# A change to a kernel

A Trainium2 kernel in raw Bass for eight cores. Each change is traced through the code before it is run; then its result is given, and at the end why.

## The inputs

From the reference program:

~~~python
D_MODEL = 2048
BATCH = 4
SEQ = 2048
DEPTH = 1
DEC_BATCH = 128
DEC_SEQ = 8
PAST_LEN = 16384
CHUNK = 128
A_GROUPS = 4
A_GROUP_DIM = 256
A_WIDTH = A_GROUPS * A_GROUP_DIM
R_HEADS = 8
R_QK_DIM = 128
R_V_DIM = 256
R_QK_WIDTH = R_HEADS * R_QK_DIM
R_V_WIDTH = R_HEADS * R_V_DIM
R_CHUNK = 128
N_MEM = 256
M_HEADS = 4
M_HEAD_DIM = 256
M_WIDTH = M_HEADS * M_HEAD_DIM
N_BRANCH = 3
D_FF = -(-8 * D_MODEL // (3 * 256)) * 256
ALPHA = (2.0 * DEPTH) ** 0.25
BETA = (8.0 * DEPTH) ** -0.25
ROPE_BASE = 10000.0
LN_EPS = 1e-5
OFF_AU = N_BRANCH * D_MODEL
OFF_AV = OFF_AU + A_WIDTH
OFF_RQ = OFF_AV + A_WIDTH
OFF_RK = OFF_RQ + R_QK_WIDTH
OFF_RV = OFF_RK + R_QK_WIDTH
OFF_RG = OFF_RV + R_V_WIDTH
OFF_MQ = OFF_RG + R_V_WIDTH
IN_WIDTH = OFF_MQ + M_WIDTH
def setup_inputs(seed: int = 0) -> dict:
    key = jax.random.key(seed)
    ks = jax.random.split(key, 32)
    f32 = jnp.float32
    def nrm(k, shape, scale):
        return jax.random.normal(k, shape, f32) * scale
    L = DEPTH
    return {
        'x_prompt': nrm(ks[0], (BATCH, SEQ, D_MODEL), 1.0),
        'x_sample': nrm(ks[1], (DEC_BATCH, DEC_SEQ, D_MODEL), 1.0),
        'mem_prompt': nrm(ks[2], (BATCH, N_MEM, D_MODEL), 1.0),
        'state_ret': nrm(ks[3], (L, DEC_BATCH, R_HEADS, R_QK_DIM, R_V_DIM), 0.1),
        'cache_mem_k': nrm(ks[4], (L, DEC_BATCH, N_MEM, M_HEADS, M_HEAD_DIM), 1.0),
        'cache_mem_v': nrm(ks[5], (L, DEC_BATCH, N_MEM, M_HEADS, M_HEAD_DIM), 1.0),
        'w_in': nrm(ks[6], (L, D_MODEL, IN_WIDTH), D_MODEL ** -0.5),
        'sgu_ln_g': 1.0 + nrm(ks[7], (L, A_GROUPS, A_GROUP_DIM), 0.02),
        'sgu_ln_b': nrm(ks[8], (L, A_GROUPS, A_GROUP_DIM), 0.02),
        'sgu_w': nrm(ks[9], (L, A_GROUPS, CHUNK, CHUNK), CHUNK ** -0.5),
        'sgu_b': 1.0 + nrm(ks[10], (L, A_GROUPS, CHUNK), 0.02),
        'w_proj_a': nrm(ks[11], (L, A_WIDTH, D_MODEL), BETA * A_WIDTH ** -0.5),
        'ret_gn_g': 1.0 + nrm(ks[12], (L, R_V_WIDTH), 0.02),
        'w_proj_b': nrm(ks[13], (L, R_V_WIDTH, D_MODEL), BETA * R_V_WIDTH ** -0.5),
        'w_mem_k': nrm(ks[14], (L, D_MODEL, M_WIDTH), D_MODEL ** -0.5),
        'w_mem_v': nrm(ks[15], (L, D_MODEL, M_WIDTH), D_MODEL ** -0.5),
        'w_proj_c': nrm(ks[16], (L, M_WIDTH, D_MODEL), BETA * M_WIDTH ** -0.5),
        'w_out': nrm(ks[17], (L, D_MODEL, D_MODEL), BETA * D_MODEL ** -0.5),
        'ln1_g': 1.0 + nrm(ks[18], (L, D_MODEL), 0.02),
        'ln1_b': nrm(ks[19], (L, D_MODEL), 0.02),
        'w_ffn_gate': nrm(ks[20], (L, D_MODEL, D_FF), D_MODEL ** -0.5),
        'w_ffn_up': nrm(ks[21], (L, D_MODEL, D_FF), D_MODEL ** -0.5),
        'w_ffn_down': nrm(ks[22], (L, D_FF, D_MODEL), BETA * D_FF ** -0.5),
        'ln2_g': 1.0 + nrm(ks[23], (L, D_MODEL), 0.02),
        'ln2_b': nrm(ks[24], (L, D_MODEL), 0.02),
    }
~~~

## The kernel

This version passes the check below. Parts that the changes do not touch are left out, as marked.

~~~python
import contextlib
import math
import numpy as np
import concourse.bass as bass
import concourse.mybir as mybir
from concourse.bass_utils import run_bass_kernel_spmd
F32 = mybir.dt.float32
BF16 = mybir.dt.bfloat16
AF = mybir.ActivationFunctionType
ALU = mybir.AluOpType
AX = mybir.AxisListType
D = 2048
NPRE = 8
NOWN = 8
NT = NOWN + 1
# ... lines 16 to 26 left out
EPS = 1e-5
ARENA_WORDS = 53200
TG = [(0, 512), (512, 512), (1024, 128)]
class Signal:
# ... lines 31 to 38 left out
    def now(self):
        return self.sem, self.n
class Banks:
    def __init__(self, tiles, ids, where, held):
        self.tiles, self.ids, self.where, self.held, self.i = tiles, ids, where, held, 0
    def take(self, t, what, key, freed):
        b = self.ids[self.i % len(self.ids)]
        self.i += 1
        if b in self.held:
            signal, at = self.held[b]
            t.wait_ge(*signal[at])
        self.held[b] = freed
        self.where[(what,) + key] = b
        return self.tiles[b]
def build_program(counts, where):
    nc = bass.Bass("TRN2", target_bir_lowering=False)
    def din(name, shape):
        return nc.dram_tensor(name, list(shape), F32, kind="ExternalInput").ap()
    def dout(name, shape):
        return nc.dram_tensor(name, list(shape), F32, kind="ExternalOutput").ap()
# ... lines 59 to 63 left out
    state = din("state", [8, 128, 16, 256])
# ... lines 65 to 67 left out
    w_av = din("w_av", [128, 16, 1024])
# ... lines 69 to 74 left out
    w_fd = din("w_fd", [11, 4, 128, 4, 512])
    sgu_wT = din("sgu_wT", [128, 2, 4, 128])
    sgu_bb = din("sgu_bb", [1, 2 * 4 * 128])
# ... lines 78 to 84 stand in the diff
    st_p = dout("st_p", [8, 128, 256])
    mk_o = dout("mk_o", [256, 1024])
    mv_o = dout("mv_o", [256, 1024])
    st_s = dout("st_s", [8, 128, 16, 256])
# ... lines 89 to 93 left out
    with contextlib.ExitStack() as es:
        arena = es.enter_context(nc.sbuf_tensor("arena", [128, ARENA_WORDS], F32))[:, :]
        ps = [es.enter_context(nc.psum_tensor("ps%d" % i, [128, 512], F32))[:, :] for i in range(8)]
        held = {}
        def sig(name, by=1):
            return Signal(es.enter_context(nc.semaphore(name)), counts.setdefault(name, {}), by)
        def landing(name, n=1):
            return [sig("%s_in%d" % (name, i), 16) for i in range(n)]
        def banks(ids):
            return Banks(ps, ids, where, held)
        def bank(what, *key):
            return ps[where.get((what,) + key, 0)]
        def f32(a, n):
# ... lines 107 to 114 stand in the diff
        X0, B0_, T0, R0 = 1264, 10480, 19696, 21744
        xT = bf(X0, 9216).rearrange("p (i k n) -> p i k n", i=NT, k=16)
        bT = bf(B0_, 9216).rearrange("p (k n) -> p k n", k=16)
        Tall = f32(T0, 2048).rearrange("p (h e) -> p h e", h=8)
# ... lines 119 to 122 left out
        kf0 = [f32(q0 + i * 128, 128) for i in range(2)]
        t10, t20 = f32(q0 + 256, 128), f32(q0 + 384, 128)
# ... lines 125 to 168 stand in the diff
        vp = bf(34544, 1024).rearrange("p (t n) -> p t n", t=2)
        memT = bf(37616, 2048).rearrange("p (k m) -> p k m", k=16)
# ... lines 171 to 198 left out
        cs_in, cb_in, cfp_in, cfo_in = (sig(n, 16) for n in ("cs_in", "cb_in", "cfp_in", "cfo_in"))
        xp_in, xo_in = landing("xp", NPRE), landing("xo", NT)
        wkv_in = landing("wkv", 2)
# ... lines 202 to 213 stand in the diff
            sig(n) for n in ("va_mm", "z_mm", "u_mm", "va_act", "u_act", "a_dve"))
        mem_in, wkp_in, mst_out, wq_in = sig("mem_in", 16), landing("wkp", 2), landing("mst", 2), landing("wq", 3)
        c_pe, c_act, c_dve = sig("c_pe"), sig("c_act"), sig("c_dve")
# ... lines 217 to 219 left out
        m_pe, m_act, m_dve = sig("m_pe"), sig("m_act"), sig("m_dve")
        ln_in, wo_in, xres_in = sig("ln_in", 16), landing("wo", 4), landing("xres", 3)
        o_pe, o_act, o_dve, o_pool, y_out = sig("o_pe"), sig("o_act"), sig("o_dve"), sig("o_pool"), sig("y_out", 16)
# ... lines 223 to 242 stand in the diff
            held.clear()
            ring = banks(range(8))
# ... lines 245 to 249 left out
            ring_a, ring_d = banks(range(4)), banks(range(4, 8))
            pre_items = [(h, i) for h in range(8) for i in range(NPRE)]
            for step in range(len(pre_items) + 1):
# ... lines 253 to 263 left out
                if step:
# ... lines 265 to 267 left out
                    p = ring_d.take(t, "d0", (h, i), (t0_up, (h, i)))
# ... lines 269 to 309 stand in the diff
                if it:
                    (h, i), j = it, nth(*it)
                    t.wait_ge(*b_dve["sm", h, i])
                    t.wait_ge(*v_ev[it])
                    p = ring_o.take(t, "o", it, (b_dve, ("on",) + it))
                    t.matmul(p[:, 0:256], scm[j % 3], v_b[j % 5], start=True, stop=False)
# ... lines 316 to 343 stand in the diff
                    i = step
                    for n in range(2):
                        p = ring.take(t, "va", (i, n), (va_act, ("g", i, n)))
# ... lines 347 to 350 left out
                if step:
# ... lines 352 to 355 left out
                    for hf in range(2):
# ... lines 357 to 361 left out
                        x.then_inc(*z_mm(i, hf))
# ... lines 363 to 495 left out
        def act_program(a):
            def copy(dst, src):
                return a.activation(dst, src, AF.Copy)
            a.wait_ge(*cs_in[0])
            for j in range(64):
# ... lines 501 to 504 left out
                a.activation(kf0[j % 2], bank("kv0", h, i)[:, 0:128], AF.Copy, scale=kscale[:, h:h + 1]).then_inc(*kf0_ev(h, i))
                if j >= 3:
                    a.wait_ge(*d0_mm[(j - 3) // 8, (j - 3) % 8])
                copy(vb0[j % 3], bank("kv0", h, i)[:, 128:384]).then_inc(*vb0_ev(h, i))
            a.wait_ge(*t0_up[7, 7])
            def cast_state(h, i):
                c = h * 8 + i
# ... lines 512 to 576 stand in the diff
                    if i >= 2:
                        a.wait_ge(*va_act["vb", i - 2])
                    a.activation(vg[i % 2][:, n * 512:(n + 1) * 512], bank("va", i, n), AF.Gelu_apprx_tanh).then_inc(*va_act("g", i, n))
                a.wait_ge(*a_dve["var", i])
                a.activation(atm, atm, AF.Sqrt).then_inc(*va_act("sq", i))
# ... lines 582 to 584 left out
                copy(vlb[i % 3], vg[i % 2]).then_inc(*va_act("vb", i))
            for c in range(8):
                for gi, (o, n) in enumerate(TG):
# ... lines 588 to 591 left out
                    a.activation(ug[j % 2][:, 0:n], bank("u", c, gi)[:, 0:n], AF.Gelu_apprx_tanh).then_inc(*u_act(c, gi))
            a.wait_ge(*a_dve["a", 7, 2])
            for j in range(4):
                for mt in range(2):
# ... lines 596 to 598 left out
                    copy(mst[j % 2][:, mt, :], bank("mkv", j, mt)).then_inc(*c_act("ms", j, mt))
# ... lines 600 to 671 left out
        def dve_program(v):
            step_ = vstep
            def rotary(dst, src, nqk, cos, sin, t1, t2, signal, *key):
                cs_ = cos.to_broadcast([128, nqk, 128])
                sa = sin[:, :, 0:64].to_broadcast([128, nqk, 64])
                sb = sin[:, :, 64:128].to_broadcast([128, nqk, 64])
                v.tensor_tensor(t1, src, cs_, ALU.mult)
                v.tensor_tensor(t2[:, :, 0:64], src[:, :, 64:128], sa, ALU.mult)
                v.tensor_tensor(t2[:, :, 64:128], src[:, :, 0:64], sb, ALU.mult).then_inc(*step_())
                v.wait_ge(*step_.now())
                v.tensor_tensor(dst, t1, t2, ALU.add).then_inc(*signal(*key))
            v.memset(Tall, 0.0).then_inc(*step_())
            v.wait_ge(*step_.now())
            v.wait_ge(*cfp_in["s"])
            one = lambda x: x.rearrange("p (j d) -> p j d", j=1)
            for step in range(65):
# ... lines 688 to 696 left out
                if step:
# ... lines 698 to 701 left out
                    v.scalar_tensor_tensor(Tall[:, h, :], Tall[:, h, :], decay(h, 128), bank("d0", h, i)[:, 0:256],
                                           ALU.mult, ALU.add).then_inc(*t0_up(h, i))
# ... lines 704 to 733 stand in the diff
                    v.wait_ge(*sc_mm[it])
                    if j >= 3:
# ... lines 736 to 798 stand in the diff
                                ).then_inc(*a_dve(*(("wsb",) if w else ("wsb0",))))
            for step in range(NT + 1):
                if step < NT:
# ... lines 802 to 808 left out
                    y.then_inc(*step_())
                    v.wait_ge(*step_.now())
                    for q in range(4):
                        y = v.bn_aggr(amv[:, q, :], ast[:, q, :])
                    y.then_inc(*step_())
                    v.wait_ge(*step_.now())
                    v.tensor_scalar(atm, amv[:, :, 1], EPS, None, ALU.add).then_inc(*a_dve("var", i))
                    v.wait_ge(*va_act["sq", i])
                    v.reciprocal(ars, atm).then_inc(*step_())
                    v.wait_ge(*step_.now())
# ... lines 819 to 906 left out
            v.tensor_copy(cT[:, 4:8, 1024:1152], bank("cs", 1).rearrange("p (k n) -> p k n", k=4)).then_inc(*c_dve("cs", 1))
# ... lines 908 to 936 left out
                v.tensor_scalar(ls[:, 26:27], ls[:, 25:26], EPS, None, ALU.add).then_inc(*o_dve("var", *at))
# ... lines 938 to 960 left out
            for g in range(NG):
                if g >= 2:
                    v.wait_ge(*f_pe["d", g - 2, 3, 8])
                for cl in range(GC):
                    c = g * GC + cl
                    for gi, (o, n) in enumerate(TG):
                        v.wait_ge(*f_act["s", c, gi])
                        v.wait_ge(*f_pe["u", c, gi])
                        v.tensor_tensor(hT[g % 2][:, cl, o:o + n], sgt[(c * 3 + gi) % 3][:, 0:n], bank("fu", c, gi)[:, 0:n],
                                        ALU.mult).then_inc(*f_dve("h", c, gi))
                order = [(n, i) for n in range(4) for i in range(NT)]
                for n, i in (order if g < NG - 1 else sorted(order, key=lambda z: z[1])):
# ... lines 973 to 975 left out
                    v.tensor_tensor(y, y, bank("d", g, n, i), ALU.add).then_inc(*f_dve("d", g, n, i))
# ... lines 977 to 979 left out
        def pool_program(g):
            def x_pre_tile(i):
                g.dma_start(out=xP[:, i, :, :], in_=xT_pre[i]).then_inc(*xp_in[i](0))
            def x_own_tile(i):
                g.dma_start(out=xT[:, i, :, :], in_=xT_own[i]).then_inc(*xo_in[i](0))
            def head_kv(h):
                g.dma_start(out=wkv[h % 2], in_=w_ret[h, :, :, 128:512]).then_inc(*wkv_in[h % 2](h))
            def head_all(h):
                g.dma_start(out=wh[h % 2], in_=w_ret[h]).then_inc(*wh_in[h % 2](h))
# ... lines 989 to 991 left out
                x_pre_tile(i)
# ... lines 993 to 1011 stand in the diff
                g.dma_start(out=wu[c % 3], in_=w_au[c]).then_inc(*wu_in[c % 3](c))
# ... lines 1013 to 1044 left out
            def add_bias(at):
                j = at[1]
                g.wait_ge(*o_dve[("g",) + at])
                g.tensor_tensor(R[j], R[j], LNT[:, 2048:4096], ALU.add).then_inc(*o_pool("b", *at))
# ... lines 1049 to 1063 left out
                add_bias(("f", i))
        def sp_program(s):
# ... lines 1066 to 1094 stand in the diff
                s.wait_ge(*c_act["ms", j, 1])
                s.dma_start(out=(mv_o if j >= 2 else mk_o)[:, (j % 2) * 512:(j % 2 + 1) * 512].rearrange("(t p) n -> p t n", p=128),
                            in_=mst[j % 2]).then_inc(*mst_out[j % 2](j))
            s.wait_ge(*m_pe["c", 15, 2])
            s.dma_start(out=LNT, in_=vec_ln[0:1, 0:4096].partition_broadcast(128)).then_inc(*ln_in("o"))
# ... lines 1100 to 1105 left out
            s.dma_start(out=LNT, in_=vec_ln[0:1, 4096:8192].partition_broadcast(128)).then_inc(*ln_in("f"))
            for i in range(NT):
                s.wait_ge(*o_pool["b", "f", i])
# ... lines 1109 to 1115 stand in the diff
        @block.tensor
        def _(t):
            pe_program(t)
        @block.scalar
        def _(a):
            act_program(a)
        @block.vector
        def _(v):
            dve_program(v)
        @block.gpsimd
        def _(g):
            pool_program(g)
        @block.sync
        def _(s):
            sp_program(s)
    return nc
def _core_consts(half):
# ... lines 1133 to 1136 left out
    cos2 = np.zeros((128, 17, 128), f32)
    sin2 = np.zeros((128, 17, 128), f32)
    for ti in range(17):
# ... lines 1140 to 1149 left out
        cos2[:, ti, 64:] = c
        sin2[:, ti, :64] = -s
# ... lines 1152 to 1167 stand in the diff
    maskT_p = (i >= j).astype(f32)
    maskT_s = ((i >= j) & (i // 8 == j // 8)).astype(f32)
    bm = (np.arange(128)[None, :] // 8 == np.arange(16)[:, None]).astype(f32)
    blockmask = np.broadcast_to(bm.reshape(1, 16 * 128), (128, 16 * 128))
# ... lines 1172 to 1174 left out
def kernel(x_prompt, x_sample, mem_prompt, state_ret, cache_mem_k, cache_mem_v,
# ... lines 1176 to 1244 left out
    st_s = np.zeros((1, 128, 8, 128, 256), f32)
# ... lines 1246 to 1259 left out
~~~

## The check

Each version is built for the chip and then run in the instruction-level simulator with its race detector on. The run must end, and the outputs must be finite and agree with the reference within bounds. A version can fail by a data race, a semaphore race, a deadlock, NaN or inf, wrong values, a read of memory that it has not written, or a refusal by the build. The simulator fills memory that was never written with NaN and refuses most reads of bytes that still belong to an earlier tile. The race detector takes semaphore waits and drains, with what follows from them, as order. Queue order serves between TensorE's matmuls and transposes, except in the row-tile case below; on another engine it does not order a compute instruction's write after an earlier compute instruction's read, whatever the distance. It also counts as data races, when nothing orders them, two engines on one PSUM bank and 32-partition quadrant, reads included; two matmuls from different row tiles of one tiling mode into one bank and quadrant; and two Pool instructions in which different Q7 cores both read or both write the same 16 partitions, the cores being counted from each operand's start partition. A wait on an engine's compute instruction covers its earlier compute instructions. Most reads of SBUF or PSUM bytes last written under another tensor's name are refused, padding included.

## Change 1, to the kernel above

~~~diff
--- before.py
+++ after.py
@@ -78,7 +78,7 @@
     vec_a = din("vec_a", [1, 2 * 1024])
     vec_g = din("vec_g", [1, 2048])
     vec_ln = din("vec_ln", [1, 4 * 2048])
-    cst_f = din("cst_f", [128, 17 * 128 * 2 + 16 + 16 + 16])
+    cst_f = din("cst_f", [128, 17 * 128 * 2 + 16 + 32 + 16])
     cst_b = din("cst_b", [128, 128 * 3 + 16 * 128])
     y_own = dout("y_own", [NOWN * 128, D])
     y_smp = dout("y_smp", [128, D])
@@ -107,8 +107,9 @@
             return arena[:, a:a + n]
         def bf(a, n):
             return arena[:, a:a + n].bitcast(BF16)
-        cs = f32(0, 48)
-        qscale, kscale, rowmask = cs[:, 0:16], cs[:, 16:32], cs[:, 32:48]
+        cs = f32(53136, 64)
+        epsq, kscale, rowmask = cs[:, 0:16], cs[:, 16:40], cs[:, 48:64]
+        halfpow = cs[:, 40:41]
         cb = bf(48, 1216)
         ident, maskT_p, maskT_s = cb[:, 0:128], cb[:, 128:256], cb[:, 256:384]
         blockmask = cb[:, 384:384 + 2048].rearrange("p (b i) -> p b i", b=16)
@@ -125,44 +126,43 @@
         kb0 = [bf(q0 + 512 + i * 64, 64) for i in range(3)]
         vb0 = [bf(q0 + 704 + i * 128, 128) for i in range(3)]
         CFO = f32(R0, 2304).rearrange("p (w t d) -> p w t d", w=2, t=9)
-        s0 = f32(R0 + 2304, 4096).rearrange("p (b e) -> p b e", b=16)
         wh = [bf(R0 + 17408 + i * 6144, 6144).rearrange("p (k n) -> p k n", k=16) for i in range(2)]
         gng = [f32(R0 + 29696 + i * 256, 256) for i in range(2)]
-        at = [R0 + 6400]
+        s0 = [f32(a, 2048).rearrange("p (b e) -> p b e", b=8) for a in (R0 + 2304, R0 + 4352, R0 + 6400)]
+        at = [R0 + 8448]
         def place(n):
             at[0] += n
             return at[0] - n
-        qk_f = [f32(place(256), 256).rearrange("p (j d) -> p j d", j=2) for _ in range(2)]
         t1_f = f32(place(256), 256).rearrange("p (j d) -> p j d", j=2)
         t2_f = f32(place(256), 256).rearrange("p (j d) -> p j d", j=2)
         qk_b = [bf(place(128), 128).rearrange("p (j d) -> p j d", j=2) for _ in range(5)]
         qkT = [bf(place(128), 128).rearrange("p (j d) -> p j d", j=2) for _ in range(4)]
         v_b = [bf(place(128), 128) for _ in range(5)]
+        v_s = bf(place(128), 128)
         scm = [bf(place(64), 64) for _ in range(3)]
         S_bf = [bf(place(128), 128) for _ in range(2)]
-        sg_f = [f32(place(256), 256) for _ in range(NT)]
-        gst = [f32(place(12), 12) for _ in range(2)]
-        on_f = f32(place(256), 256)
+        sg_f = [f32(place(256), 256) for _ in range(5)]
+        gst = [f32(place(12), 12) for _ in range(3)]
+        on_f = [f32(R0 + 30208 + i * 256, 256) for i in range(2)]
         bg_b = [bf(place(128), 128) for _ in range(3)]
         qmk = bf(place(1024), 1024).rearrange("p (b i) -> p b i", b=16)
         kmk = bf(place(1024), 1024).rearrange("p (b d) -> p b d", b=16)
         s0bf = bf(place(2048), 2048).rearrange("p (b e) -> p b e", b=16)
-        stmp = f32(place(512), 512).rearrange("p (b e) -> p b e", b=2)
         assert at[0] <= R0 + 17408, at[0] - R0
         aT = bf(19696, 4608).rearrange("p (k n) -> p k n", k=8)
-        WV = bf(24304, 8192).rearrange("p (k n) -> p k n", k=16)
-        LNA = f32(32496, 2048)
-        BSB = f32(34544, 1024).rearrange("p (w g i) -> p w g i", w=2, g=4)
-        WSF = f32(35568, 1024).rearrange("p (w g i) -> p w g i", w=2, g=4)
-        WSB = bf(36592, 512).rearrange("p (w g i) -> p w g i", w=2, g=4)
-        zT = f32(37104, 9216).rearrange("p (k n) -> p k n", k=8)
-        vg = [f32(46320 + i * 1024, 1024) for i in range(2)]
-        vlb = [bf(48368 + i * 512, 512) for i in range(3)]
-        ast = f32(49904, 24).rearrange("p (g s) -> p g s", g=4)
-        amv = f32(49928, 8).rearrange("p (g s) -> p g s", g=4)
-        atm, ars = f32(49936, 4), f32(49940, 4)
-        wu = [bf(50032 + i * 1024, 1024).rearrange("p (k n) -> p k n", k=16) for i in range(3)]
-        ug = [f32(24304 + i * 512, 512) for i in range(2)]
+        WV = bf(R0 + 17408, 8192).rearrange("p (k n) -> p k n", k=16)
+        LNA = f32(33520, 2048)
+        BSB = f32(35568, 1024).rearrange("p (w g i) -> p w g i", w=2, g=4)
+        WSF = f32(36592, 1024).rearrange("p (w g i) -> p w g i", w=2, g=4)
+        WSB = bf(37616, 512).rearrange("p (w g i) -> p w g i", w=2, g=4)
+        zT = f32(24304, 9216).rearrange("p (k n) -> p k n", k=8)
+        vg = [f32(47344 + i * 1024, 1024) for i in range(2)]
+        vlb = [bf(49392 + i * 512, 512) for i in range(3)]
+        ast = f32(50928, 24).rearrange("p (g s) -> p g s", g=4)
+        amv = f32(50952, 8).rearrange("p (g s) -> p g s", g=4)
+        atm, ars = f32(50960, 4), f32(50964, 4)
+        wu = [bf(a, 1024).rearrange("p (k n) -> p k n", k=16) for a in (38128, 51008, 52032)]
+        ug = [f32(R0 + 17408 + i * 512, 512) for i in range(2)]
         cT = bf(24304, 4608).rearrange("p (k n) -> p k n", k=8)
         qmT = bf(28912, 4608).rearrange("p (k n) -> p k n", k=8)
         kTp = bf(33520, 1024).rearrange("p (k m) -> p k m", k=8)
@@ -202,12 +202,12 @@
         kv0_mm, kf0_ev, vb0_ev, rot0, d0_mm, t0_up = (
             sig(n) for n in ("kv0_mm", "kf0_ev", "vb0_ev", "rot0", "d0_mm", "t0_up"))
         wh_in, gng_in = landing("wh", 2), landing("gng", 2)
-        s0_in, s0_out, tall_out = sig("s0_in", 16), sig("s0_out", 16), sig("tall_out", 16)
-        g_mm, qkv_mm, qk_tr, sc_mm, o_mm, dT_mm, bg_tr, ds_mm = (
-            sig(n) for n in ("g_mm", "qkv_mm", "qk_tr", "sc_mm", "o_mm", "dT_mm", "bg_tr", "ds_mm"))
-        g_silu, qk_ev, v_ev, qkT_act, S_cast, rstd_act, bT_act, s0_cast, s0_new = (
-            sig(n) for n in ("g_silu", "qk_ev", "v_ev", "qkT_act", "S_cast", "rstd_act", "bT_act", "s0_cast", "s0_new"))
-        b_dve = sig("b_dve")
+        s0_in, s0_out, tall_out = landing("s0", 3), [sig("s0_out%d" % i, 16) for i in range(3)], sig("tall_out", 16)
+        vg_mm, qk_mm, qk_tr, sc_mm, o_mm, dT_mm, bg_tr, ds_mm = (
+            sig(n) for n in ("vg_mm", "qk_mm", "qk_tr", "sc_mm", "o_mm", "dT_mm", "bg_tr", "ds_mm"))
+        g_silu, v_ev, qkT_act, S_cast, bT_act, s0_cast = (
+            sig(n) for n in ("g_silu", "v_ev", "qkT_act", "S_cast", "bT_act", "s0_cast"))
+        b_dve, b_pool = sig("b_dve"), sig("b_pool")
         wv_in, atab_in, wu_in = sig("wv_in", 16), sig("atab_in", 16), landing("wu", 3)
         cvs_out = sig("cvs_out", 16)
         va_mm, z_mm, u_mm, va_act, u_act, a_dve = (
@@ -223,20 +223,24 @@
         wgu_in, wd_in = landing("wgu", 6), landing("wd", 4)
         f_pe, f_act, f_dve = sig("f_pe"), sig("f_act"), sig("f_dve")
         block = es.enter_context(nc.Block())
-        b_items = [(h, i) for h in range(8) for i in range(NT)]
-        def head_at(step):
-            return step // NT if step % NT == 3 and step // NT < 8 else None
+        b_items = [(h, i) for h in range(8) for i in [NOWN] + list(range(NOWN))]
         def item(step, lag):
             return b_items[step - lag] if 0 <= step - lag < len(b_items) else None
         def nth(h, i):
-            return h * NT + i
+            return h * NT + (i + 1) % NT
         def decay(h, n):
             return math.exp(n * math.log1p(-(2.0 ** (-5.0 - h))))
         def by_act(h, i):
-            return nth(h, i) % 2 == 0
+            return True
+        def ds_item(step):
+            h, bp = step // NT, step % NT - 1
+            return (h, bp) if h < 8 and bp >= 0 else None
+        def s0_of(h, bp):
+            return s0[(2 * h + bp // 4) % 3][:, (bp % 4) * 2:(bp % 4) * 2 + 2, :]
+        B_STEPS = len(b_items) + 5
         m_groups = (("g0", (4, 5)), ("a", (0,)), ("g1", (6, 7)), ("b", (1, 2)), ("g2", (8, 9)), ("c", (3,)))
         def pe_use(h, i):
-            return ds_mm[h, 7] if i == NOWN else dT_mm[h, i]
+            return o_mm[h, i] if i == NOWN else dT_mm[h, i]
         def o_of_cast(c):
             return o_mm[c // 8, c % 8]
         def pe_program(t):
@@ -269,41 +273,24 @@
                     j = h * NPRE + i
                     t.matmul(p[:, 0:256], kb0[j % 3], vb0[j % 3], start=True, stop=True).then_inc(*d0_mm(h, i))
             t.wait_ge(*cb_in[0])
-            ring_a, ring_t, ring_o, ring_dt, ring_ds = (
-                banks((0, 1)), banks((2, 3, 4)), banks((5, 6)), banks((7,)), banks((7, 5, 6)))
-            for step in range(len(b_items) + 4):
-                h = head_at(step)
-                if h is not None:
-                    for i in range(NT):
-                        if h == 0:
-                            t.wait_ge(*xo_in[i][0])
-                        p = ring_a.take(t, "g", (h, i), (g_silu, (h, i)))
-                        for k in range(16):
-                            x = t.matmul(p[:, 0:256], xT[:, i, k, :], wh[h % 2][:, k, 512:768],
-                                         start=k == 0, stop=k == 15)
-                        x.then_inc(*g_mm(h, i))
+            ring_qk, ring_vg, ring_t, ring_o, ring_ds = (
+                banks((0, 1)), banks((2,)), banks((3, 4)), banks((5, 6)), banks((7,)))
+            for step in range(B_STEPS):
                 it = item(step, 0)
                 if it:
                     h, i = it
                     if h == 0:
                         t.wait_ge(*xo_in[i][0])
-                    if i == 0:
+                    if i == NOWN:
                         t.wait_ge(*wh_in[h % 2][h])
-                    p = ring_a.take(t, "qkv", it, (v_ev, it))
+                    p = ring_qk.take(t, "qk", it, (b_dve, ("rot",) + it))
                     for k in range(16):
-                        x = t.matmul(p, xT[:, i, k, :], wh[h % 2][:, k, 0:512], start=k == 0, stop=k == 15)
-                    x.then_inc(*qkv_mm(h, i))
-                it = item(step, 1)
+                        x = t.matmul(p[:, 0:256], xT[:, i, k, :], wh[h % 2][:, k, 0:256], start=k == 0, stop=k == 15)
+                    x.then_inc(*qk_mm(h, i))
+                it = item(step, 2)
                 if it:
                     j = nth(*it)
-                    t.wait_ge(*b_dve[("rot",) + it])
-                    p = ring_t.take(t, "qkT", it, (qkT_act, it) if by_act(*it) else (b_dve, ("qkT",) + it)).bitcast(BF16)
-                    t.transpose(p[:, 0:128], qk_b[j % 5][:, 0, :], ident)
-                    t.transpose(p[:, 128:256], qk_b[j % 5][:, 1, :], ident).then_inc(*qk_tr(*it))
-                it = item(step, 2)
-                if it:
-                    j = nth(*it)
-                    t.wait_ge(*(qkT_act[it] if by_act(*it) else b_dve[("qkT",) + it]))
+                    t.wait_ge(*qkT_act[it])
                     p = ring_t.take(t, "sc", it, (b_dve, ("sm",) + it))
                     t.matmul(p[:, 0:128], qkT[j % 4][:, 1, :], qkT[j % 4][:, 0, :], start=True, stop=True).then_inc(*sc_mm(*it))
                 it = item(step, 3)
@@ -316,28 +303,43 @@
                     if i < NOWN:
                         t.wait_ge(*S_cast[it])
                         t.matmul(p[:, 0:256], qkT[j % 4][:, 0, :], S_bf[(h * 8 + i) % 2], start=False, stop=True).then_inc(*o_mm(*it))
-                        p = ring_dt.take(t, "dT", it, (b_dve, ("T",) + it))
-                        t.matmul(p[:, 0:256], qk_b[j % 5][:, 1, :], v_b[j % 5], start=True, stop=True).then_inc(*dT_mm(*it))
+                        t.matmul(p[:, 256:512], qk_b[j % 5][:, 1, :], v_b[j % 5], start=True, stop=True).then_inc(*dT_mm(*it))
                     else:
-                        t.wait_ge(*b_dve["qmk", h])
-                        t.wait_ge(*s0_cast[h])
+                        t.wait_ge(*b_pool["qmk", h])
+                        t.wait_ge(*s0_cast[h, 1])
                         for b in range(16):
                             x = t.matmul(p[:, 0:256], qmk[:, b, :], s0bf[:, b, :], start=False, stop=b == 15)
                         x.then_inc(*o_mm(*it))
-                it = item(step, 4)
+                it = item(step, 0)
+                if it:
+                    h, i = it
+                    p = ring_vg.take(t, "vg", it, (g_silu, it))
+                    for k in range(16):
+                        x = t.matmul(p, xT[:, i, k, :], wh[h % 2][:, k, 256:768], start=k == 0, stop=k == 15)
+                    x.then_inc(*vg_mm(h, i))
+                it = item(step, 1)
+                if it:
+                    j = nth(*it)
+                    t.wait_ge(*b_dve[("rot",) + it])
+                    p = ring_t.take(t, "qkT", it, (qkT_act, it)).bitcast(BF16)
+                    t.transpose(p[:, 0:128], qk_b[j % 5][:, 0, :], ident)
+                    t.transpose(p[:, 128:256], qk_b[j % 5][:, 1, :], ident).then_inc(*qk_tr(*it))
+                it = item(step, 5)
                 if it:
                     (h, i), j = it, nth(*it)
                     t.wait_ge(*b_dve["bg", h, i])
-                    p = ring_t.take(t, "bgT", it, (bT_act, it) if by_act(*it) else (b_dve, ("bT",) + it)).bitcast(BF16)
+                    p = ring_t.take(t, "bgT", it, (bT_act, it)).bitcast(BF16)
                     t.transpose(p[:, 0:128], bg_b[j % 3][:, 0:128], ident)
                     t.transpose(p[:, 128:256], bg_b[j % 3][:, 128:256], ident).then_inc(*bg_tr(*it))
-                    if i == NOWN:
-                        t.wait_ge(*b_dve["kmk", h])
-                        for bp in range(8):
-                            p = ring_ds.take(t, "ds", (h, bp), (b_dve, ("stmp", h, bp)))
-                            for q in range(2):
-                                x = t.matmul(p[:, q * 256:(q + 1) * 256], kmk[:, bp * 2 + q, :], v_b[j % 5], start=True, stop=True)
-                            x.then_inc(*ds_mm(h, bp))
+                it = ds_item(step)
+                if it:
+                    h, bp = it
+                    if bp == 0:
+                        t.wait_ge(*b_pool["kmk", h])
+                    p = ring_ds.take(t, "ds", it, (b_dve, ("s0",) + it))
+                    for q in range(2):
+                        x = t.matmul(p[:, q * 256:(q + 1) * 256], kmk[:, bp * 2 + q, :], v_s, start=True, stop=True)
+                    x.then_inc(*ds_mm(*it))
             t.wait_ge(*wv_in[1])
             for step in range(NT + 1):
                 if step < NT:
@@ -512,65 +514,61 @@
                 if c >= 2:
                     a.wait_ge(*o_of_cast(c - 2))
                 a.activation(S_bf[c % 2], Tall[:, h, :], AF.Copy, scale=decay(h, 128)).then_inc(*S_cast(h, i))
-            for step in range(len(b_items) + 4):
-                h = head_at(step)
-                if h is not None:
-                    cast_state(h, 0)
-                    for i in range(NT):
-                        a.wait_ge(*g_mm[h, i])
-                        if h:
-                            a.wait_ge(*b_dve["bg", h - 1, i])
-                        a.activation(sg_f[i], bank("g", h, i)[:, 0:256], AF.Silu).then_inc(*g_silu(h, i))
+            def cast_s0(h, hf):
+                a.wait_ge(*s0_in[(2 * h + hf) % 3][h, hf])
+                if h:
+                    a.wait_ge(*o_mm[h - 1, NOWN])
+                copy(s0bf[:, hf * 8:hf * 8 + 8, :], s0[(2 * h + hf) % 3]).then_inc(*s0_cast(h, hf))
+            cast_s0(0, 0)
+            for step in range(B_STEPS):
                 it = item(step, 0)
                 if it:
                     (h, i), j = it, nth(*it)
-                    p = bank("qkv", h, i)
+                    p = bank("vg", h, i)
                     row = (8 if i == NOWN else 0) + h
-                    a.wait_ge(*qkv_mm[it])
-                    if j >= 2:
-                        a.wait_ge(*b_dve[("rot",) + b_items[j - 2]])
-                    a.activation(qk_f[j % 2][:, 0, :], p[:, 0:128], AF.Copy, scale=qscale[:, row:row + 1])
-                    a.activation(qk_f[j % 2][:, 1, :], p[:, 128:256], AF.Copy, scale=kscale[:, row:row + 1]).then_inc(*qk_ev(*it))
+                    a.wait_ge(*vg_mm[it])
                     if j >= 5:
                         a.wait_ge(*pe_use(*b_items[j - 5]))
-                    copy(v_b[j % 5], p[:, 256:512]).then_inc(*v_ev(*it))
+                    a.activation(v_b[j % 5], p[:, 0:256], AF.Copy, scale=kscale[:, row:row + 1]).then_inc(*v_ev(*it))
+                    if i == NOWN:
+                        if h:
+                            a.wait_ge(*ds_mm[h - 1, 7])
+                        a.activation(v_s, p[:, 0:256], AF.Copy, scale=kscale[:, 16 + h:17 + h])
+                    if j >= 5:
+                        a.wait_ge(*b_dve[("on",) + b_items[j - 5]])
+                    a.activation(sg_f[j % 5], p[:, 256:512], AF.Silu).then_inc(*g_silu(h, i))
+                    if i == 1:
+                        cast_state(h, 0)
+                    if i == NOWN:
+                        cast_s0(h, 1)
+                    if i == NOWN - 1 and h < 7:
+                        cast_s0(h + 1, 0)
                 it = item(step, 1)
-                if it and by_act(*it):
+                if it:
                     j = nth(*it)
                     a.wait_ge(*qk_tr[it])
                     if j >= 4:
                         a.wait_ge(*o_mm[b_items[j - 4]])
+                    if it[1] == 3:
+                        a.wait_ge(*b_pool["qmk", it[0]])
                     copy(qkT[j % 4], bank("qkT", *it).bitcast(BF16)[:, 0:256].rearrange("p (j d) -> p j d", j=2)).then_inc(*qkT_act(*it))
-                it = item(step, 2)
-                if it and it[1] == NOWN:
-                    h = it[0]
-                    a.wait_ge(*s0_in[h])
-                    if h:
-                        a.wait_ge(*o_mm[h - 1, NOWN])
-                    copy(s0bf, s0).then_inc(*s0_cast(h))
                 it = item(step, 3)
                 if it:
-                    (h, i), j = it, nth(*it)
+                    h, i = it
                     if i < NOWN:
                         a.wait_ge(*b_dve["T", h, i])
                         if i < NOWN - 1:
                             cast_state(h, i + 1)
                         else:
                             a.activation(Tall[:, h, :], Tall[:, h, :], AF.Copy, scale=decay(h, 128)).then_inc(*S_cast(h, NOWN))
-                    a.wait_ge(*b_dve["var", h, i])
-                    a.activation(gst[j % 2][:, 9:10], gst[j % 2][:, 8:9], AF.Sqrt).then_inc(*rstd_act(*it))
-                it = item(step, 4)
+                it = item(step, 5)
                 if it:
                     h, i = it
-                    if by_act(*it):
-                        a.wait_ge(*bg_tr[it])
-                        copy(bT[:, 2 * h:2 * h + 2, i * 128:(i + 1) * 128],
-                             bank("bgT", *it).bitcast(BF16)[:, 0:256].rearrange("p (j d) -> p j d", j=2)).then_inc(*bT_act(*it))
-                    if i == NOWN:
-                        for bp in range(8):
-                            a.wait_ge(*b_dve["stmp", h, bp])
-                            a.activation(s0[:, bp * 2:bp * 2 + 2, :], stmp, AF.Copy, scale=decay(h, 8)).then_inc(*s0_new(h, bp))
-            a.wait_ge(*s0_out[7])
+                    a.wait_ge(*bg_tr[it])
+                    copy(bT[:, 2 * h:2 * h + 2, i * 128:(i + 1) * 128],
+                         bank("bgT", *it).bitcast(BF16)[:, 0:256].rearrange("p (j d) -> p j d", j=2)).then_inc(*bT_act(*it))
+            a.wait_ge(*s0_out[0][7, 1])
+            a.wait_ge(*s0_out[2][7, 0])
             for i in range(NT):
                 for n in range(2):
                     a.wait_ge(*va_mm[i, n])
@@ -704,30 +702,35 @@
             v.wait_ge(*cb_in[0])
             v.wait_ge(*vb0_ev[7, 7])
             v.wait_ge(*cfo_in["s"])
-            for step in range(len(b_items) + 4):
-                h = head_at(step)
-                if h is not None:
-                    v.wait_ge(*gng_in[h % 2][h])
-                    for i in range(NT):
-                        v.wait_ge(*g_silu[h, i])
-                        v.tensor_tensor(sg_f[i], sg_f[i], gng[h % 2], ALU.mult).then_inc(*b_dve("sg", h, i))
+            for step in range(B_STEPS):
+                it = item(step, 4)
+                if it:
+                    (h, i), j = it, nth(*it)
+                    g = gst[j % 3]
+                    if i == NOWN:
+                        v.wait_ge(*gng_in[h % 2][h])
+                    v.wait_ge(*b_pool["rstd", h, i])
+                    v.wait_ge(*g_silu[it])
+                    if j >= 2:
+                        v.wait_ge(*b_dve[("bg",) + b_items[j - 2]])
+                    v.scalar_tensor_tensor(on_f[j % 2], bank("o", h, i)[:, 0:256], g[:, 6:7], sg_f[j % 5],
+                                           ALU.subtract, ALU.mult).then_inc(*b_dve("on", h, i))
+                    v.wait_ge(*b_dve["on", h, i])
+                    if j >= 3:
+                        v.wait_ge(*bg_tr[b_items[j - 3]])
+                    v.scalar_tensor_tensor(bg_b[j % 3], on_f[j % 2], g[:, 8:9], gng[h % 2], ALU.mult, ALU.mult).then_inc(*b_dve("bg", h, i))
                 it = item(step, 0)
                 if it:
                     (h, i), j = it, nth(*it)
-                    v.wait_ge(*qk_ev[it])
+                    v.wait_ge(*qk_mm[it])
                     if j:
                         v.wait_ge(*b_dve[("rot",) + b_items[j - 1]])
                     if j >= 5:
                         v.wait_ge(*pe_use(*b_items[j - 5]))
-                    rotary(qk_b[j % 5], qk_f[j % 2], 2, CFO[:, 0, i:i + 1, :], CFO[:, 1, i:i + 1, :], t1_f, t2_f, b_dve, "rot", h, i)
-                it = item(step, 1)
-                if it and not by_act(*it):
-                    j = nth(*it)
-                    v.wait_ge(*qk_tr[it])
-                    if j >= 4:
-                        v.wait_ge(*o_mm[b_items[j - 4]])
-                    v.tensor_copy(qkT[j % 4], bank("qkT", *it).bitcast(BF16)[:, 0:256].rearrange("p (j d) -> p j d", j=2)
-                                  ).then_inc(*b_dve("qkT", *it))
+                    if i == 4:
+                        v.wait_ge(*b_pool["kmk", h])
+                    rotary(qk_b[j % 5], bank("qk", h, i)[:, 0:256].rearrange("p (j d) -> p j d", j=2), 2,
+                           CFO[:, 0, i:i + 1, :], CFO[:, 1, i:i + 1, :], t1_f, t2_f, b_dve, "rot", h, i)
                 it = item(step, 2)
                 if it:
                     (h, i), j = it, nth(*it)
@@ -736,63 +739,34 @@
                         v.wait_ge(*o_mm[b_items[j - 3]])
                     v.tensor_tensor(scm[j % 3], bank("sc", h, i)[:, 0:128], maskT_s if i == NOWN else maskT_p,
                                     ALU.mult).then_inc(*b_dve("sm", h, i))
-                    if i == NOWN:
-                        v.wait_ge(*(qkT_act[it] if by_act(*it) else b_dve[("qkT",) + it]))
-                        if h:
-                            v.wait_ge(*o_mm[h - 1, NOWN])
-                        v.tensor_tensor(qmk, qkT[j % 4][:, 0:1, :].to_broadcast([128, 16, 128]), blockmask, ALU.mult
-                                        ).then_inc(*b_dve("qmk", h))
                 it = item(step, 3)
                 if it:
                     (h, i), j = it, nth(*it)
-                    g = gst[j % 2]
-                    p = bank("o", h, i)[:, 0:256]
+                    row = (8 if i == NOWN else 0) + h
+                    g = gst[j % 3]
                     if i < NOWN:
                         v.wait_ge(*dT_mm[it])
                         v.wait_ge(*S_cast[it])
-                        v.scalar_tensor_tensor(Tall[:, h, :], Tall[:, h, :], decay(h, 128), bank("dT", h, i)[:, 0:256],
+                        v.scalar_tensor_tensor(Tall[:, h, :], Tall[:, h, :], decay(h, 128), bank("o", h, i)[:, 256:512],
                                                ALU.mult, ALU.add).then_inc(*b_dve("T", h, i))
                     v.wait_ge(*o_mm[it])
-                    if j >= 2:
-                        v.wait_ge(*b_dve[("on",) + b_items[j - 2]])
-                    v.bn_stats(g[:, 0:6], p).then_inc(*step_())
+                    if j >= 3:
+                        v.wait_ge(*b_dve[("bg",) + b_items[j - 3]])
+                    v.bn_stats(g[:, 0:6], bank("o", h, i)[:, 0:256]).then_inc(*step_())
                     v.wait_ge(*step_.now())
                     v.bn_aggr(g[:, 6:8], g[:, 0:6]).then_inc(*step_())
                     v.wait_ge(*step_.now())
-                    v.tensor_scalar(g[:, 8:9], g[:, 7:8], EPS, None, ALU.add).then_inc(*b_dve("var", h, i))
-                    v.wait_ge(*rstd_act[it])
-                    v.reciprocal(g[:, 10:11], g[:, 9:10]).then_inc(*step_())
-                    v.wait_ge(*step_.now())
-                    if j:
-                        v.wait_ge(*b_dve[("bg",) + b_items[j - 1]])
-                    v.tensor_scalar(on_f, p, g[:, 6:7], g[:, 10:11], ALU.subtract, ALU.mult).then_inc(*b_dve("on", h, i))
-                    v.wait_ge(*b_dve["on", h, i])
-                    v.wait_ge(*b_dve["sg", h, i])
-                    if j >= 3:
-                        v.wait_ge(*bg_tr[b_items[j - 3]])
-                    v.tensor_tensor(bg_b[j % 3], on_f, sg_f[i], ALU.mult).then_inc(*b_dve("bg", h, i))
-                it = item(step, 4)
-                if it:
-                    (h, i), j = it, nth(*it)
-                    if not by_act(*it):
-                        v.wait_ge(*bg_tr[it])
-                        v.tensor_copy(bT[:, 2 * h:2 * h + 2, i * 128:(i + 1) * 128],
-                                      bank("bgT", *it).bitcast(BF16)[:, 0:256].rearrange("p (j d) -> p j d", j=2)
-                                      ).then_inc(*b_dve("bT", *it))
-                    if i == NOWN:
-                        if h:
-                            v.wait_ge(*ds_mm[h - 1, 7])
-                        v.tensor_tensor(kmk, qk_b[j % 5][:, 1:2, :].to_broadcast([128, 16, 128]),
-                                        rowmask.unsqueeze(2).to_broadcast([128, 16, 128]), ALU.mult).then_inc(*b_dve("kmk", h))
-                        for bp in range(8):
-                            v.wait_ge(*ds_mm[h, bp])
-                            if bp or h:
-                                v.wait_ge(*(s0_new[h, bp - 1] if bp else s0_new[h - 1, 7]))
-                            if bp == 0:
-                                v.wait_ge(*s0_in[h])
-                            v.tensor_tensor(stmp, bank("ds", h, bp).rearrange("p (b e) -> p b e", b=2),
-                                            s0[:, bp * 2:bp * 2 + 2, :], ALU.add).then_inc(*b_dve("stmp", h, bp))
-            v.wait_ge(*s0_out[7])
+                    v.tensor_scalar(g[:, 9:10], g[:, 7:8], epsq[:, row:row + 1], None, ALU.add).then_inc(*b_dve("var", h, i))
+                it = ds_item(step)
+                if it:
+                    h, bp = it
+                    v.wait_ge(*ds_mm[it])
+                    v.wait_ge(*s0_cast[h, 1])
+                    x = s0_of(h, bp)
+                    v.scalar_tensor_tensor(x, x, decay(h, 8), bank("ds", h, bp).rearrange("p (b e) -> p b e", b=2),
+                                           ALU.mult, ALU.add).then_inc(*b_dve("s0", h, bp))
+            v.wait_ge(*s0_out[0][7, 1])
+            v.wait_ge(*s0_out[2][7, 0])
             v.wait_ge(*atab_in["w"])
             for w, mask in enumerate((maskT_p, maskT_s)):
                 v.tensor_tensor(WSB[:, w, :, :], WSF[:, w, :, :], mask.unsqueeze(1).to_broadcast([128, 4, 128]), ALU.mult
@@ -993,19 +967,45 @@
             head_kv(1)
             g.dma_start(out=cb, in_=cst_b[:, :]).then_inc(*cb_in(0))
             for h in range(2, 8):
-                x_own_tile(h - 2)
+                x_own_tile((h - 3) % NT)
                 g.wait_ge(*kv0_mm[h - 2, 7])
                 head_kv(h)
             head_all(0)
-            for i in range(6, NT):
+            for i in range(5, NOWN):
                 x_own_tile(i)
             head_all(1)
-            for h in range(2, 8):
-                g.wait_ge(*qkv_mm[h - 2, 8])
-                head_all(h)
-            g.wait_ge(*s0_out[7])
-            for q in range(2):
-                g.dma_start(out=WV[:, 8 * q:8 * q + 8, :], in_=w_av[:, 8 * q:8 * q + 8, :]).then_inc(*wv_in(q))
+            for step in range(B_STEPS):
+                it = item(step, 0)
+                if it and it[1] == NOWN:
+                    h, j = it[0], nth(*it)
+                    g.wait_ge(*b_dve["rot", h, NOWN])
+                    if h:
+                        g.wait_ge(*ds_mm[h - 1, 7])
+                    g.tensor_tensor(kmk, qk_b[j % 5][:, 1:2, :].to_broadcast([128, 16, 128]),
+                                    rowmask.unsqueeze(2).to_broadcast([128, 16, 128]), ALU.mult).then_inc(*b_pool("kmk", h))
+                if it and it[1] == NOWN - 1:
+                    h = it[0]
+                    g.wait_ge(*vg_mm[it])
+                    if h < 6:
+                        head_all(h + 2)
+                    else:
+                        k0, k1 = ((0, 12), (12, 16))[h - 6]
+                        g.dma_start(out=WV[:, k0:k1, :], in_=w_av[:, k0:k1, :]).then_inc(*wv_in(h - 6))
+                it = item(step, 1)
+                if it and it[1] == NOWN:
+                    h, j = it[0], nth(*it)
+                    g.wait_ge(*qkT_act[it])
+                    if h:
+                        g.wait_ge(*o_mm[h - 1, NOWN])
+                    g.tensor_tensor(qmk, qkT[j % 4][:, 0:1, :].to_broadcast([128, 16, 128]), blockmask, ALU.mult).then_inc(*b_pool("qmk", h))
+                it = item(step, 3)
+                if it:
+                    (h, i), j = it, nth(*it)
+                    q = gst[j % 3]
+                    g.wait_ge(*b_dve["var", h, i])
+                    g.tensor_tensor(q[:, 8:9], q[:, 9:10], halfpow, ALU.pow).then_inc(*b_pool("rstd", h, i))
+            g.wait_ge(*s0_out[0][7, 1])
+            g.wait_ge(*s0_out[2][7, 0])
             for c in range(8):
                 if c >= 3:
                     g.wait_ge(*u_mm[c - 3, 2])
@@ -1066,29 +1066,41 @@
             o0 = 2 * 17 * 128
             cos_ = cst_f[:, 0:17 * 128].rearrange("p (t d) -> p t d", t=17)
             sin_ = cst_f[:, 17 * 128:o0].rearrange("p (t d) -> p t d", t=17)
-            s.dma_start(out=cs, in_=cst_f[:, o0:o0 + 48]).then_inc(*cs_in(0))
+            s.dma_start(out=cs, in_=cst_f[:, o0:o0 + 64]).then_inc(*cs_in(0))
             s.dma_start(out=CFP[:, 0, :, :], in_=cos_[:, 0:8, :]).then_inc(*cfp_in("c"))
             s.dma_start(out=CFP[:, 1, :, :], in_=sin_[:, 0:8, :]).then_inc(*cfp_in("s"))
             s.wait_ge(*kv0_mm[7, 7])
             s.dma_start(out=CFO[:, 0, :, :], in_=cos_[:, 8:17, :]).then_inc(*cfo_in("c"))
             s.dma_start(out=CFO[:, 1, :, :], in_=sin_[:, 8:17, :]).then_inc(*cfo_in("s"))
-            for h in range(8):
+            def s0_load(n):
+                if n >= 3:
+                    s.wait_ge(*s0_out[n % 3][(n - 3) // 2, (n - 3) % 2])
+                h, hf = n // 2, n % 2
+                s.dma_start(out=s0[n % 3], in_=state[h, :, hf * 8:hf * 8 + 8, :]).then_inc(*s0_in[n % 3](h, hf))
+            def gain_load(h):
                 if h >= 2:
-                    s.wait_ge(*b_dve["sg", h - 2, 8])
+                    s.wait_ge(*b_dve["bg", h - 2, NOWN - 1])
                 s.dma_start(out=gng[h % 2], in_=vec_g[0:1, h * 256:(h + 1) * 256].partition_broadcast(128)).then_inc(*gng_in[h % 2](h))
-                if h:
-                    s.wait_ge(*s0_new[h - 1, 7])
-                    s.dma_start(out=st_s[h - 1], in_=s0).then_inc(*s0_out(h - 1))
-                    s.wait_ge(*s0_out[h - 1])
-                s.dma_start(out=s0, in_=state[h]).then_inc(*s0_in(h))
-            s.wait_ge(*s0_new[7, 7])
-            s.dma_start(out=st_s[7], in_=s0).then_inc(*s0_out(7))
+            s0_load(0)
+            s0_load(1)
+            gain_load(0)
+            gain_load(1)
+            s0_load(2)
+            for n in range(16):
+                h, hf = n // 2, n % 2
+                s.wait_ge(*b_dve["s0", h, hf * 4 + 3])
+                s.dma_start(out=st_s[h, :, hf * 8:hf * 8 + 8, :], in_=s0[n % 3]).then_inc(*s0_out[n % 3](h, hf))
+                if n + 3 < 16:
+                    s0_load(n + 3)
+                if hf and 1 <= h < 7:
+                    gain_load(h + 1)
             s.wait_ge(*S_cast[7, NOWN])
             s.dma_start(out=st_p.rearrange("h d e -> d h e"), in_=Tall).then_inc(*tall_out(0))
-            s.wait_ge(*s0_out[7])
+            s.wait_ge(*s0_out[0][7, 1])
+            s.wait_ge(*s0_out[2][7, 0])
             s.dma_start(out=LNA, in_=vec_a[0:1, :].partition_broadcast(128)).then_inc(*atab_in("l"))
-            s.dma_start(out=f32(34544, 1024), in_=sgu_bb[0:1, :].partition_broadcast(128)).then_inc(*atab_in("b"))
-            s.dma_start(out=f32(35568, 1024), in_=sgu_wT.rearrange("j w g i -> j (w g i)")).then_inc(*atab_in("w"))
+            s.dma_start(out=f32(35568, 1024), in_=sgu_bb[0:1, :].partition_broadcast(128)).then_inc(*atab_in("b"))
+            s.dma_start(out=f32(36592, 1024), in_=sgu_wT.rearrange("j w g i -> j (w g i)")).then_inc(*atab_in("w"))
             s.wait_ge(*a_dve["ln", 8])
             s.dma_start(out=cv_s[:, :], in_=vg[0]).then_inc(*cvs_out(0))
             for j in range(4):
@@ -1109,7 +1121,8 @@
                 s.dma_start(out=yrows(i), in_=R[i]).then_inc(*y_out(i))
             s.wait_ge(*y_out.now())
             s.wait_ge(*tall_out.now())
-            s.wait_ge(*s0_out.now())
+            for q in s0_out:
+                s.wait_ge(*q.now())
             s.wait_ge(*cvs_out.now())
             for q in mst_out:
                 s.wait_ge(*q.now())
@@ -1152,16 +1165,18 @@
         sin2[:, ti, 64:] = s
     hh = np.arange(8, dtype=np.float64)
     lg = np.log1p(-(2.0 ** (-5.0 - hh)))
-    qs = np.zeros((128, 16), f32)
-    ks = np.zeros((128, 16), f32)
+    eq = np.zeros((128, 16), f32)
+    ks = np.zeros((128, 32), f32)
     ip = p.astype(np.float64)
     isq = (p % 8).astype(np.float64)
-    qs[:, 0:8] = np.exp((ip[:, None] + 1.0) * lg[None, :])
+    eq[:, 0:8] = 1e-5 * np.exp(-2.0 * (ip[:, None] + 1.0) * lg[None, :])
+    eq[:, 8:16] = 1e-5 * np.exp(-2.0 * (isq[:, None] + 1.0) * lg[None, :])
     ks[:, 0:8] = np.exp(-(ip[:, None] + 1.0) * lg[None, :]) * (128.0 ** -0.5)
-    qs[:, 8:16] = np.exp((isq[:, None] + 1.0) * lg[None, :])
     ks[:, 8:16] = np.exp(-(isq[:, None] + 1.0) * lg[None, :]) * (128.0 ** -0.5)
+    ks[:, 24] = -0.5
+    ks[:, 16:24] = np.exp((7.0 - isq[:, None]) * lg[None, :]) * (128.0 ** -0.5)
     rowmask = (p[:, None] // 8 == np.arange(16)[None, :]).astype(f32)
-    cst_f = np.concatenate([cos2.reshape(128, -1), sin2.reshape(128, -1), qs, ks, rowmask], axis=1).astype(f32)
+    cst_f = np.concatenate([cos2.reshape(128, -1), sin2.reshape(128, -1), eq, ks, rowmask], axis=1).astype(f32)
     ident = np.eye(128, dtype=f32)
     j = p[:, None]
     i = p[None, :]
~~~

### Trace

1. The diff, hunk by hunk.
- `cst_f` grows by 16 columns. `cs` moves to word 53136 as 64 words, split into `epsq`, `kscale`, `halfpow` and `rowmask`.
- Layout: `s0` becomes three half buffers, `qk_f` and `stmp` go, `v_s` is new, and `sg_f` shrinks to 5. `gst` becomes 3 and `on_f` two buffers at R0+30208. `WV`, `LNA`, `zT`, `vg` and `wu` move.
- Semaphores: per-slot `s0_in` and `s0_out`, new `vg_mm`, `qk_mm` and `b_pool`.
- Item order puts the sample tile first in each head, and `ds_item` spreads the state update over steps 9h+1 to 9h+8.
- PE: banks 0,1 qk; 2 vg; 3,4 transposes and scores; 5,6 o plus dT; 7 ds.
- ACT, DVE, Pool and SP follow that. Pool now does `kmk`, `qmk` and the power for rstd.
- The phase-end waits become `s0_out[0][7, 1]` and `s0_out[2][7, 0]`. Host constants follow.

2. Does the space fit? The `place` entries from `t1_f` on add 512+640+512+640+128+192+256+1280+36+384+1024+1024+2048 = 8676 words. 8448+8676 = 17124, under the asserted 17408. `cs` ends at 53200, equal to `ARENA_WORDS`, and the last `wu` ends at 53056, so `cs` is clear of it.

3. Constants. `ks` has 32 columns, and `cs[:, 16:40]` gives kscale columns 0 to 23. Host column 24 lands at `cs` column 40, which is `halfpow`, and `rowmask` is 48:64. The total 16+32+16 = 64 matches the DMA.

4. Arithmetic. The q scale is dropped, which scales o by a per-row factor. Since eps is multiplied by the inverse square of the dropped q scale, the normalised value is unchanged. Moving the k scale onto `v_b` keeps each token's product. `v_s` uses exp((7-isq)·lg), and `s0` is multiplied by `decay(h, 8)`, which equals the former (s0+ds)·decay. The values agree.

5. PSUM bank 5/6: o sits in columns 0:256 and dT in 256:512. The dT matmul has `start=True` only after the o group has stopped. The Trainium skill says such a start clears bits and not data, so o survives. DVE reads only after `dT_mm`, and reuse waits for `("on",)`, issued after the T update. Bank 2 is reused after `g_silu`, the later of ACT's two reads. Bank 7 waits for `("s0",)`. No collision appears.

6. Deadlock, tried at head h. `kmk` at step 9h needs `rot` and `ds_mm[h-1,7]` (step 9h-1). `qmk` at 9h+1 feeds o at 9h+3. `rstd` in Pool's step s feeds DVE's step s+1. ACT's silu at s waits for `on` of item s-5, made at DVE step s-1. SP stores n, then loads n+3 after that store's own count. `gain_load(h+1)` waits for `bg[h-1, 7]`, made at step 9h+3, while SP arrives after step 9h+8. All waits point backwards.

7. Other ring buffers: `kmk` reads `qk_b[j%5]`, and DVE's rewrite five items later (i=4) waits for `b_pool["kmk", h]`. `qkT[j%4]` four items later (i=3) waits for `qmk`. `gst[j%3]` waits for `bg` of j-3, which follows Pool's power. These close.

8. `WV` spans 39152 to 47344. Its first 12 k-rows are 6144 words, exactly `wh[0]`, loaded after `vg_mm[6,7]`. The other 2048 words lie in `wh[1]`, loaded after `vg_mm[7,7]`. The qk matmul precedes vg in PE order, so both readers are done.

9. Phase end. What does `s0_out[0][7, 1]` still cover? Its store waits for `b_dve["s0", 7, 7]`, which is `ds_item` step 7·9+8 = 71. The last normalisation is item 71, (7,7): its `var` is at DVE step 74 and its `on` and `bg` at step 75. In the old code the state store came from sample item 71 in stage 4, after that item's `bg`. The new order loses this cover.

10. Do Pool's `wu` loads get order some other way? Pool's last loop work is `g.wait_ge(*b_dve["var", h, i])` for (7,7) and then the `rstd` power. Next come the two `s0_out` waits, then `g.dma_start(out=wu[c % 3], ...)` for c = 0, 1, 2 with no further wait. `wu[1]` is 51008 to 52032 and `wu[2]` is 52032 to 53056. `gng[1]` is 51696 to 51952, inside `wu[1]`. `on_f[1]` is 51952+256 = 52208 to 52464, inside `wu[2]`.

DVE at step 75 waits for `b_pool["rstd", 7, 7]`, then writes `on_f[1]` (71%2) and reads it with `gng[1]`. Thus the last `on`/`bg` and the weight loads both follow `rstd` and neither follows the other. That is an unordered pair of accesses.

11. Does SP have the same hole? It waits for `S_cast[7, NOWN]`, which only follows the T update, and for the two stores. Then it loads `LNA` at 33520 to 35568, that is R0+11776 to R0+13824. The placements put `sg_f` at R0+11328 to 12608, `gst` to 12644, `bg_b` to 13028 and `qmk` to 14052.

Item 71 uses `sg_f[1]` (R0+11584 to 11840), `gst[2]` and `bg_b[2]`. These are still written and read at DVE steps 74 and 75, and PE transposes `bg_b[2]` at step 76. No wait of SP covers them. A second and wider race therefore stands beside the first, and it can corrupt statistics as well.

12. Could PE order help? DMA queues hold nothing for another engine, and neither queue waits for `bg`, `bg_tr` or `bT_act` of (7,7). `wu[0]` at 38128 overlaps only the end of `s0bf` (R0+15076 to 17124) and the gap before R0+17408. Its last reader, o of (7,8), precedes the ds matmuls, so that one is closed.

13. `s0` grows into R0+6400 to R0+8448 and is loaded after `kv0_mm[7, 7]`. The base `q0` of the first phase is in left-out lines, so nothing is concluded there.

14. Weighing. Space, constants, arithmetic and progress hold on the printed lines. The new item order moves the state store ahead of the last normalisation, while the overlay loads still use that store as their gate. The missing order holds on every schedule, so a race detector that follows waits should report it. Wrong values are the lesser alternative, since a real overwrite depends on timing. The forecast is a data race at the end of the retention phase, on `LNA` over `sg_f`/`gst`/`bg_b` or `wu` over `gng`/`on_f`.

Verdict before the run: it fails with a data race (chance of passing: 4 in 100).

### Result

The version failed with a data race.

~~~text
RaceCondition: Single-core race (core 0)
WRITE(arena) without proper synchronization with prior op READ(arena) which is DVE instruction #1166, but this WRITE is only synchronized with DVE instructions through #1164. The current op is SDMA packets on HWDGE queue of SP (qSPDynamicHW) engines 0,1,2,3,4,5,6,7,8,9,10,11,12,13,14,15 (#46 on engine 0).
Prior Instruction I-25083 : DVE BNStatsAggregate out=[dt.float32@arena_set+34382:[[53200, 128], [1, 2]]] in=[dt.float32@arena_set+34376:[[53200, 128], [1, 6]]]  update:S[dve_step]++1
Current Instruction I-29657 :  SP DMACopy out=[dt.float32@arena_set+33520:[[53200, 128], [1, 2048]]] in=[dt.float32@vec_a_set:[[0, 128], [1, 2048]]] queue=qSPDynamicHW mode=Copy oob_is_err=True cce_op=AluOpType.bypass single_packet=False ant_dge_precooked=True  update:S[atab_in]+=16
~~~

## Trying a fix

Steps 9 to 11 found it. DVE #1166 reads words 34376 to 34381, `gst[2]`, for item (7,7), inside the SP load of `LNA` at 33520. SP is synchronised only through #1164, the T update behind `S_cast[7, NOWN]`. A wait on `bg_tr[7, 7]` covers that item's DVE work and PE's reads of `bg_b`; Pool's `wu` loads need it too.

~~~diff
--- before.py
+++ after.py
@@ -1007,4 +1007,5 @@
             g.wait_ge(*s0_out[0][7, 1])
             g.wait_ge(*s0_out[2][7, 0])
+            g.wait_ge(*bg_tr[7, 7])
             for c in range(8):
                 if c >= 3:
@@ -1099,4 +1100,5 @@
             s.wait_ge(*s0_out[0][7, 1])
             s.wait_ge(*s0_out[2][7, 0])
+            s.wait_ge(*bg_tr[7, 7])
             s.dma_start(out=LNA, in_=vec_a[0:1, :].partition_broadcast(128)).then_inc(*atab_in("l"))
             s.dma_start(out=f32(35568, 1024), in_=sgu_bb[0:1, :].partition_broadcast(128)).then_inc(*atab_in("b"))
~~~

`bg_tr[7, 7]` follows `bg` of (7,7), which follows its `on`, so both overlay loads come after the last readers of `sg_f`, `gst`, `bg_b`, `gng` and `on_f`. PE reaches the transposes at step 76 without needing either load, so no cycle arises, and no count or space changes. The remaining risk is a second overlap that the first fault hid: later loads in left-out lines may meet the moved `wu`, `ug` or `vg`. Chance of passing: 84 in 100.

The patched version passed the check.

The run confirms that the two waits suffice for the check; it was not run on a chip. The patch cures the `LNA` race. The Pool hunk also orders the `wu` loads, but no run tested either hunk alone. It keeps the whole change and gives up only the overlap of those loads with the last item's normalisation and PE transposes. The forecast's worry about left-out lines was a guess, and no such fault was reported.

## Why change 1 failed

Deciding rule, from the check: a wait on an engine's compute instruction covers that instruction, the engine's earlier compute instructions and what those had waited for, but nothing that the engine runs later. Before the change the sample tile's `stmp` adds followed its `bg` on DVE, so `s0_out[7]` protected these loads. By the Trainium skill's architecture overview, unsynchronised access to one memory is a real hazard, so a chip could overwrite the statistics; not run.

The trace in hindsight. The forecast was right. Step 9 found the moved cover and step 11 the pair reported.

False: step 5, "the later of ACT's two reads": on a sample tile ACT reads bank 2 three times (`v_b`, `v_s`, silu); its conclusion stands. Step 12, "precedes the ds matmuls": o of (7,8) is at step 66, after ds (7,0) and (7,1) at steps 64 and 65; it does precede ds (7,7), so the closing stands.

Step 10's race on `wu` was not reported; the patched version closes it with the Pool wait. Step 13 rested on left-out lines; the patched version passed, so no fault there was reported.

To carry over. When a change reorders items so that a store used as a phase-end gate finishes earlier, list what the old gate covered by queue order, and for each load over reused arena words name the wait that follows the last read and the last write there.
